# A change to a kernel

A Trainium2 kernel in Tile for eight cores. Each change is traced through the code before it is run; then its result is given, and at the end why.

## The inputs

From the reference program:

~~~python
D_MODEL = 1024
BATCH = 1
SEQ = 256
DEPTH = 2
N_MIXERS = 2
PLE_DIM = 256
FFN_HIDDEN = ((8 * D_MODEL // 3 + 255) // 256) * 256
DA_HEADS = 8
DA_HEAD_DIM = D_MODEL // (2 * DA_HEADS)
Q_BLOCK = 128
NA_HEADS = 16
NA_HEAD_DIM = D_MODEL // NA_HEADS
GRID_W = 64
NA_KR = 8
NA_KC = 16
NORM_EPS = 1e-6
SUBLN_EPS = 1e-5
DEPTH_2 = 1
N_META = 16
D_MIX = D_MODEL
HEAD_DIM = 64
D_ATTN = D_MIX // 2
N_ATTN_HEADS = D_ATTN // HEAD_DIM
D_CONV = D_MIX - D_ATTN
N_CONV_GROUPS = D_CONV // HEAD_DIM
CONV_WIDTH = 3
D_FF = 4 * D_MODEL
EPS = 1e-5
NEG_INF = -1e30
D_IN_PROJ = 3 * D_ATTN + N_ATTN_HEADS + 3 * D_CONV
_drawn_inputs = setup_float32
def setup_float32(seed=0):
    out = dict(first_inputs(seed))
    for name, value in second_inputs(seed + 1).items():
        if name != "x":
            out[name + "_2"] = value
    return out
def setup_float32(seed=0):
    import zlib
    import numpy as np
    out = dict(_drawn_inputs(seed))
    spreads = {}
    factors = {'norm_ple': 4.416,
     'da_lambda_k1': 8.0,
     'da_lambda_q2': 8.0,
     'out_norm_g_2': 3.834,
     'norm_mlp_g_2': 3.586,
     'final_norm_g_2': 2.697}
    for name, (base, spread) in spreads.items():
        noise = np.random.default_rng([zlib.crc32(name.encode()), seed]).standard_normal(out[name].shape)
        drawn = base * np.exp(spread * noise) if base else spread * noise
        out[name] = __import__('jax').numpy.asarray(drawn.astype(out[name].dtype))
    for name, factor in factors.items():
        out[name] = (out[name] * factor).astype(out[name].dtype)
    return out
def setup_inputs():
    return {k: jnp.asarray(v).astype(jnp.bfloat16) for k, v in setup_float32(0).items()}
~~~

## The kernel

This version passes the check below. Parts that the changes do not touch are left out, as marked.

~~~python
import math
import numpy as np
import ml_dtypes
import concourse.bass as bass
import concourse.tile as tile
from concourse import mybir
F32 = mybir.dt.float32
BF = mybir.dt.bfloat16
AF = mybir.ActivationFunctionType
ALU = mybir.AluOpType
AX = mybir.AxisListType
G8 = [list(range(8))]
C8 = ("core_a", "core_b", "hbm")
BIG = 1.0e30
# ... lines 15 to 26 left out
def _consts():
    q = np.arange(256)
    dist = np.abs(q[:, None] - q[None, :]).astype(np.float32) * 8.0
    dist = dist.reshape(2, 128, 256).transpose(1, 0, 2)
# ... lines 31 to 35 left out
    nam = np.where(ok, 0.0, -8.0 * BIG).astype(np.float32)
    nam = np.tile(nam, (2, 4))
# ... lines 38 to 41 left out
    ident = np.eye(128, dtype=np.float32)
    blk = np.zeros((128, 128), np.float32)
    blk[:64, :64] = 1
    blk[64:, 64:] = 1
    c = np.concatenate([ident, ident[::-1], blk, np.ones((128, 128), np.float32)], 1)
# ... lines 47 to 53 stand in the diff
    dist_np, slopes_np, nam_np, cm_np, c_np = _consts()
    dist_d = nc.inline_tensor(dist_np, name="dist_c")
    slopes_d = nc.inline_tensor(slopes_np, name="slopes_c")
    nam_d = nc.inline_tensor(nam_np, name="nam_c")
# ... lines 58 to 60 left out
    with ExitStack() as es:
        W = es.enter_context(tc.sbuf_pool(name="wts", bufs=1))
        A = es.enter_context(tc.sbuf_pool(name="act", bufs=1))
        T = es.enter_context(tc.sbuf_pool(name="tmp", bufs=1))
        RX = es.enter_context(tc.sbuf_pool(name="rxp", bufs=3))
        PS = es.enter_context(tc.psum_pool(name="ps", bufs=7))
        PSW = es.enter_context(tc.psum_pool(name="psw", bufs=1))
        es.enter_context(tc.manual_schedule(engines={E_.PE, E_.Activation, E_.DVE, E_.SP}))
        V, S_, P = nc.vector, nc.scalar, nc.tensor
        def ps(shape, dt=F32):
            t = PS.tile([128, 512 if dt == F32 else 1024], dt, name="ps", tag="ps")
            n = int(np.prod(shape[1:]))
            v = t[0:shape[0], 0:n]
            if len(shape) == 3:
                v = v.rearrange("p (a b) -> p a b", a=shape[1])
            return v
# ... lines 77 to 82 stand in the diff
        SYNC = mybir.DependencyInfo(mybir.DependencyClass.Sync, mybir.DependencyReason.DATA)
# ... lines 84 to 91 stand in the diff
        LNEXP = "natural_log_exp_and_others"
        gq = nc.gpsimd
        idt = A.tile([128, 128], BF, name="idt")
        gq.memset(idt[:], 0.0)
        gq.affine_select(out=idt[:], in_=idt[:], compare_op=ALU.not_equal, fill=1.0, base=0, pattern=[[-1, 128]], channel_multiplier=1)
        ident = idt[:]
        x_sb = A.tile([32, 1024], BF, name="x_sb")
        ld(x_sb[:], ins["x"][0])
# ... lines 100 to 105 stand in the diff
        ones_t = A.tile([128, 128], BF, name="ones_t")
        V.memset(ones_t[:], 1.0)
        ones = ones_t[:]
        one32 = A.tile([1, 1], F32, name="one32")
        V.memset(one32[:], 1.0)
        gA = A.tile([5, 128], BF, name="gA")
# ... lines 112 to 114 left out
        V.memset(gC[:], 0.0)
        eps6 = A.tile([128, 1], F32, name="eps6")
        gq.memset(eps6[:], 1e-6)
        eps5 = A.tile([128, 1], F32, name="eps5")
# ... lines 119 to 142 stand in the diff
            ld(p_sb[:], ins["p"][:, 0].rearrange("l t c -> t l c"))
        def small_b():
            ld(csb[:], c_d[:, 128:384])
            ld(gC[0:8, :], ins["norm_final"][:].rearrange("(k p) -> k p", p=128))
            for i, n in enumerate(["norm_mix_g_2", "norm_mlp_g_2"]):
                ld(gC[8 + 8 * i:16 + 8 * i, :], ins[n][0].rearrange("(k p) -> k p", p=128))
            ld(gC[24:32, :], ins["final_norm_g_2"][:].rearrange("(k p) -> k p", p=128))
            ld(gC[32:35, :], ins["na_b_qkv"][0].rearrange("(a b) -> a b", a=3)[:, bass.ds(pid * 128, 128)])
# ... lines 151 to 157 stand in the diff
                for i in range(2):
                    for r2 in range(2):
                        src = bass.AP(base.tensor, h * 465 + (7 - (2 * i + 1 - r2)) * 31 - 48, [[1, 64], [31, 4], [1, 64]])
                        ld(nabf[64 * r2:64 * r2 + 64, h, i, :].rearrange("p (a b) -> p a b", a=4), src)
# ... lines 162 to 165 left out
        wqkv, wo, wg, wu, wd, wpg, wpp = [], [], [], [], [], [], []
# ... lines 167 to 170 left out
        def qkv_part(t, src, i, n, after=None):
            sv = src[0, :, bass.ds(pid * 128 + 1024 * i, 128)].rearrange("(k p) c -> p k c", p=128)
            for j in range(8 // n):
                ld(t[:, n * j:n * j + n, 128 * i:128 * i + 128], sv[:, n * j:n * j + n, :], after)
        def load_o(l, src):
            t = wt(f"wo{l}", [128, 8, 1024])
# ... lines 177 to 198 stand in the diff
        wps = PSW.tile([128, 512], F32, name="wps")
        def warm(n, dep=None, w=256):
            r = wz[:] if dep is None else dep
            for _ in range(n):
                P.matmul(wps[:, 0:w], wz[:, 0:128], r[:, 0:w], start=True, stop=True)
        GN = {}
        def gains(src, n, nm):
            pt = ps([128, n], BF)
            P.transpose(pt, src, ident[0:n, 0:n])
            t = A.tile([128, n], F32, name=nm)
            V.tensor_copy(t[:], pt)
            return t
        def gbc(n, w, j=None):
            g = GN[n] if j is None else GN[n][:, 4 * j:4 * j + 4]
            return g.unsqueeze(2).to_broadcast([128, 8 if j is None else 4, w])
        def rsqrt(shape, ss, n, eps, tag=""):
            lnv = T.tile(shape, F32, name="lnv", tag=f"lnv{shape[1]}{tag}")
            S_.activation(lnv[:], ss, AF.Ln, bias=eps[:], scale=1.0 / n)
            rs = T.tile(shape, F32, name="rs", tag=f"rs{shape[1]}{tag}", bufs=2 if shape[1] == 32 else 1)
            S_.activation(rs[:], lnv[:], AF.Exp, scale=-0.5)
            return rs
        def flat(t):
            return t[:].rearrange("p k t -> p (k t)")
        def square(h3, tag, dve=False):
            sq = T.tile([128, 4, 32], BF, name="sq", tag=tag)
# ... lines 224 to 233 left out
        def scaled(h3, g, j, dt=BF, tag="hg"):
            hg = T.tile([128, 4, 32], dt, name="hg", tag=f"{tag}{j}", bufs=2 if tag == "hg" else 1)
            return hg, V.tensor_tensor(out=hg[:], in0=h3, in1=gbc(g, 32, j), op=ALU.mult)
        def preload():
            S_.preload_act_table_set(LNEXP)
        ncoll = [0]
        def xchg(items):
            i = ncoll[0]
# ... lines 242 to 248 stand in the diff
                    incs.append(cc.remote_dma_broadcast_einops(dsts[j][:], src, remote_sem=cc.sems[j], **{kind: pat}))
                for j, inc in enumerate(incs):
                    cc.wait_inc(cc.sems[j], inc, acquire=[dsts[j][:]])
            return dsts
        def gather(hg, rs, extra=()):
# ... lines 254 to 269 left out
        def residual(h, acc, name):
            hnew = A.tile([128, 4, 32], F32, name=name)
            V.tensor_tensor(out=hnew[:], in0=h, in1=acc, op=ALU.add)
            return hnew
        def rscol(rsb):
            acc = ps([128, 2])
# ... lines 276 to 282 stand in the diff
            V.tensor_scalar(out=d[:], in0=ident, scalar1=r, scalar2=None, op0=ALU.mult)
            return d
        def ttr(S, bias, w, mx, sc):
            ns = T.tile([128, 272], F32, name="ns", tag="ns", bufs=4)
            V.tensor_tensor_reduce(out=ns[:, 0:w], in0=S, in1=bias, op0=ALU.add, op1=ALU.min, scale=-sc, scalar=3.0e38, accum_out=mx)
            return ns
        def expo(ns, w, mx, sm=None):
            p_ = T.tile([128, 272], BF, name="p_", tag="p_", bufs=4)
            S_.activation(p_[:, 0:w], ns[:, 0:w], AF.Exp, bias=mx, scale=-1.0, **({} if sm is None else {"accum_out": sm}))
            return p_
        warm(6, None, 512)
        pt = ps([128, 8, 32], BF)
# ... lines 295 to 298 left out
        hg, sqs = [], []
        for j in range(2):
            t, last = scaled(pt[:, 4 * j:4 * j + 4, :], "mix0", j)
            hg.append(t)
# ... lines 303 to 317 stand in the diff
        wqkv.append(t)
        load_o(1, ins["na_w_o"])
        load_ffn(1)
        small_c()
        load_ple(1)
        w2 = wt("w2", [128, 8, 385])
# ... lines 324 to 340 left out
        ss = sumsq(sqs)
        rs = rsqrt([128, 32], ss, 1024, eps6)
        h = []
        for j in range(2):
            t = A.tile([128, 4, 32], F32, name=f"h0_{j}")
# ... lines 346 to 352 stand in the diff
            pt = ps([128, 2, 32], BF)
            for k in range(2):
                P.transpose(pt[:, k, :], p_sb[:, l, 128 * k:128 * k + 128], ident[0:32, 0:32])
            V.tensor_copy(pT[:, l], pt)
            acc = ps([128, 8, 32])
            for m in range(8):
                for k in range(2):
                    P.matmul(acc[:, m, :], wpp[l][:, k, 128 * m:128 * m + 128], pT[:, l, k, :], start=(k == 0), stop=(k == 1))
            t = A.tile([128, 8, 32], BF, name=f"pp{l}")
            V.tensor_copy(t[:], acc)
            pp.append(t)
        def qk_psum(l, ag):
            w = wqkv[l]
            accs = [ps([128, 256]), ps([128, 256])]
            for j in range(2):
# ... lines 368 to 378 stand in the diff
                for m in range(2):
# ... lines 380 to 385 stand in the diff
            for i in range(2):
# ... lines 387 to 427 stand in the diff
            def tr(i):
                V.reciprocal(rc[:, 2 * i:2 * i + 2], sm[:, 2 * i:2 * i + 2])
                d = [diag(rc[:, 2 * i:2 * i + 1])]
                nr1 = T.tile([128, 1], F32, name="nr1", tag="nr1", bufs=2)
                V.tensor_tensor(out=nr1[:], in0=rc[:, 2 * i + 1:2 * i + 2], in1=nlam[:], op=ALU.mult)
                d.append(diag(nr1[:]))
                for kt in range(2):
                    pt = ps([128, 128])
# ... lines 436 to 441 left out
            def pv(i):
# ... lines 443 to 445 left out
                sq = T.tile([128, 128], BF, name="osq", tag="osq", bufs=2)
                S_.activation(sq[:], o, AF.Square)
                return o, sq
            def head_ss(sq):
# ... lines 450 to 462 stand in the diff
            rs1 = rsqrt([128, 128], ss1, 128, eps5, "_1")
            V.scalar_tensor_tensor(out=os_[:, qs[1]], in0=o1, scalar=subg[:], in1=rs1[:], op0=ALU.mult, op1=ALU.mult)
            gtB = gains(gB[:], 32, "gtB")
            for i, n in enumerate(["ffn0", "ffn1", "ple0", "ple1"]):
                GN[n] = gtB[:, 8 * i:8 * i + 8]
            return os_
        def attn1(ag, rsb):
# ... lines 470 to 485 stand in the diff
                for m in range(2):
# ... lines 487 to 498 stand in the diff
            for i in range(2):
                for m in range(2):
                    pt = ps([128, 2, 128])
                    for kt in range(2):
                        P.matmul(pt[:, kt, :], pr[i, m][:, 128 * kt:128 * kt + 128], ident, start=True, stop=True)
                    if m == 0:
# ... lines 505 to 512 stand in the diff
                    ms = slice(64 * m, 64 * m + 64)
                    for kt in range(2):
                        P.matmul(s[ms, :], ones[:, 0:64], aT[:, m, kt, qs[i]], start=(kt == 0), stop=(kt == 1))
                for m in range(2):
# ... lines 517 to 525 stand in the diff
                self.g, self.dve, self.hg, self.sq, self.hs, self.tag = g, dve, [], [], [], tag
            def half(self, hj):
                j = len(self.hg)
                self.hs.append(hj)
                self.hg.append(scaled(hj[:], self.g, j, tag=self.tag)[0])
                if not self.dve:
                    self.sq.append(square(hj[:], f"sq{j}"))
            def squares(self):
                if self.dve:
                    self.sq = [square(hj[:], f"sq{j}", True) for j, hj in enumerate(self.hs)]
# ... lines 536 to 544 stand in the diff
                hs.append(residual(h[j][:], cols_half(orx, w, j), f"{name}{j}"))
# ... lines 546 to 552 stand in the diff
            def mm(m, k):
                n = kp[k]
                P.matmul(accs[m], wdn[0:n, k, 128 * m:128 * m + 128], acts[k], start=(k == 0), stop=(k == nk - 1))
# ... lines 556 to 558 left out
            for j in range(2):
                ys.append(T.tile([128, 8, 4, 32], BF, name="y", tag=f"y{j}"))
# ... lines 561 to 575 left out
            def total(j):
                acc = ps([128, 4, 32])
                af = acc.rearrange("p a b -> p (a b)")
                for s in range(8):
                    P.matmul(af, ident, r[j][:, s, :], start=(s == 0), stop=(s == 7))
                return acc
            return total
        def ffn(ag, rsb, l, fill):
# ... lines 584 to 604 left out
            for m in range(3):
                n = kp[m]
                acc = ps([n, 256])
                for j in range(2):
                    mmh(acc, lambda k: wu[l][:, k, 128 * m:128 * m + n], ag, j)
                if m == 1:
                    gate2(2)
# ... lines 612 to 618 stand in the diff
            hs, z = [], [ps([128, 4, 32]), ps([128, 4, 32])]
            def zpass(j, mh):
                for m in range(4):
                    mm = 4 * mh + m
# ... lines 623 to 660 stand in the diff
        ag, rsb = gather(nn.hg, rs)
# ... lines 662 to 679 stand in the diff
                P.transpose(pt[:, k, :], meta_sb[:, 128 * k:128 * k + 128], ident[0:16, 0:16])
            mh = T.tile([128, 8, 16], F32, name="mh", tag="mh")
# ... lines 682 to 700 stand in the diff
            V.tensor_tensor(out=t[:], in0=h[j][:], in1=gbc("final", 32, j), op=ALU.mult)
# ... lines 702 to 719 stand in the diff
        ag = [r[j][:].rearrange("p k r t -> p k (r t)") for j in range(2)]
        rsb = r[2][:, 0].rearrange("p r t -> p (r t)")
        rsk = r[2][:, 1].rearrange("p r t -> p (r t)")
# ... lines 723 to 735 left out
        fx = T.tile([128, 272], F32, name="fx", tag="fx")
        kc = T.tile([128, 272], BF, name="kc", tag="kc")
        z = T.tile([128, 272], F32, name="z", tag="z")
        v2 = T.tile([128, 3, 64], BF, name="v2", tag="v2")
        V.tensor_copy(fx[:, 0:16], accm[:, 0, :])
        V.tensor_copy(kc[:, 0:16], accm[:, 1, :])
        V.tensor_tensor(out=z[64:128, 0:16], in0=kc[64:128, 0:16], in1=accm[64:128, 2, :], op=ALU.mult)
# ... lines 743 to 747 left out
        acc_f, acc_b, acc_a, acc_u = (ps([128, 256]) for _ in range(4))
        for j in range(2):
            mmh(acc_f, wf, ag, j)
            mmh(acc_b, wb, ag, j)
# ... lines 752 to 772 stand in the diff
            kw = kws[i]
            S = ps([128, kw])
            P.matmul(S, qb[0:64, qs[i]], kc[0:64, 0:kw], start=True, stop=True)
# ... lines 776 to 827 stand in the diff
        for j in range(2):
            for m in range(2):
                mmh(accs[m], lambda k: wf1[:, k, 128 * m:128 * m + 128], ag, j)
# ... lines 831 to 837 left out
        total = down_rs(wf2, 4, [128] * 4, [act[:, m, :] for m in range(4)], lambda dep: warm(6, dep, 128))
# ... lines 839 to 848 left out
        for k in range(8):
            for j in range(4):
                P.matmul(ssc[32 * j:32 * j + 32, 0:1], sqs[k // 4][:, k % 4, :], ones[:, 0:1], start=(k == 0), stop=(k == 7),
                         tile_position=(0, 32 * j))
# ... lines 853 to 859 stand in the diff
~~~

## The check

Each version is built for the chip and then run in the instruction-level simulator with its race detector on. The run must end, and the outputs must be finite and agree with the reference within bounds. A version can fail by a data race, a semaphore race, a deadlock, NaN or inf, wrong values, a read of memory that it has not written, or a refusal by the build. The simulator fills memory that was never written with NaN and refuses most reads of bytes that still belong to an earlier tile. Tile gives a tile its slot at its first write; tiles of one tag take their slots in the order in which the code first writes them, while other ready work may be reordered; a deadlock over slots is found when the kernel is built.

## Change 1, to the kernel above

~~~diff
--- before.py
+++ after.py
@@ -47,7 +47,8 @@
     return (dist.astype(ml_dtypes.bfloat16), np.ascontiguousarray(slopes), nam.astype(ml_dtypes.bfloat16),
             cm.astype(ml_dtypes.bfloat16), c.astype(ml_dtypes.bfloat16))
 E_ = mybir.EngineType
-WIN = 6
+WIN = 4
+EARLY = 40
 def kernel(tc, ins, outs):
     nc = tc.nc
     out = outs[0]
@@ -77,6 +78,8 @@
         def wt(name, shape):
             if name[:2] == "wo" or name[:3] == "wpg":
                 return W.tile(shape, BF, name=name, tag="wo", bufs=3)
+            if name[:3] == "wpp":
+                return W.tile(shape, BF, name=name, tag=name, bufs=1)
             if name in ("wqkv0", "wqkv1", "w2"):
                 return W.tile(shape, BF, name=name, tag="wq", bufs=2)
             return W.tile(shape, BF, name=name)
@@ -84,8 +87,9 @@
         issued = []
         def ld(o, i, after=None):
             d = nc.sync.dma_start(out=o, in_=i)
-            if len(issued) >= WIN:
-                tc.add_manual_dep(d.ins, issued[-WIN].ins.name, SYNC, reason="load window")
+            win = WIN if len(issued) > EARLY else 7
+            if len(issued) >= win:
+                tc.add_manual_dep(d.ins, issued[-win].ins.name, SYNC, reason="load window")
             if after is not None:
                 tc.add_manual_dep(d.ins, after.ins.name, SYNC, reason="behind the send")
             issued.append(d)
@@ -100,6 +104,8 @@
         g1 = A.tile([16, 128], BF, name="g1")
         S_.dma_start(out=g1[:], in_=ins["norm_mix"][:, :].rearrange("l (k p) -> (l k) p", p=128))
         S_.preload_act_table_set(LNEXP)
+        dist = A.tile([128, 2, 256], BF, name="dist")
+        S_.dma_start(out=dist[:], in_=dist_d[:, :, :])
         pid = nc.sync.partition_id()
         wz = A.tile([128, 512], BF, name="wz")
         V.memset(wz[:], 0.0)
@@ -119,24 +125,23 @@
         gq.memset(eps5[:], 1e-5)
         ones32 = A.tile([64, 128], F32, name="ones32")
         gq.memset(ones32[:], 1.0)
+        eps56 = A.tile([128, 1], F32, name="eps56")
+        gq.memset(eps56[:], 1e-11)
+        for i, n in enumerate(["da_lambda_q1", "da_lambda_k1", "da_lambda_q2", "da_lambda_k2"]):
+            gq.dma_start(out=gA[1 + i:2 + i, 0:64], in_=ins[n][0:1, :])
+        gq.dma_start(out=gA[0:1, :], in_=ins["da_subln"][0:1, :])
         csb = A.tile([128, 256], BF, name="csb")
         rident, blk = csb[:, 0:128], csb[:, 128:256]
         slope = A.tile([128, 1], F32, name="slope")
-        dist = A.tile([128, 2, 256], BF, name="dist")
         bff = A.tile([128, 1], F32, name="bff")
         bfb = A.tile([128, 1], BF, name="bfb")
-        bvb = A.tile([128, 128], BF, name="bvb")
+        bqb = A.tile([128, 128], BF, name="bqb")
         p_sb = A.tile([32, 2, 256], BF, name="p_sb")
         meta_sb = A.tile([16, 1024], BF, name="meta_sb")
         nam = A.tile([128, 256], BF, name="nam")
         cm = A.tile([128, 2, 272], BF, name="cm")
         nabf = A.tile([128, 2, 2, 256], BF, name="nabf")
         def small_0():
-            ld(slope[:], slopes_d[bass.ds(pid, 1), :, :].rearrange("a p b -> (a p) b"))
-            ld(dist[:], dist_d[:, :, :])
-            for i, n in enumerate(["da_lambda_q1", "da_lambda_k1", "da_lambda_q2", "da_lambda_k2"]):
-                ld(gA[1 + i:2 + i, 0:64], ins[n][0:1, :])
-            ld(gA[0:1, :], ins["da_subln"][0:1, :])
             for i, n in [(0, "norm_ffn"), (1, "norm_ple")]:
                 ld(gB[16 * i:16 * i + 16, :], ins[n][:, :].rearrange("l (k p) -> (l k) p", p=128))
         def small_a():
@@ -151,7 +156,6 @@
             ld(gC[35:36, :].rearrange("p (a b) -> p a b", a=2),
                ins["out_norm_g_2"][0].rearrange("(a b) -> a b", a=2)[:, bass.ds(pid * 64, 64)].unsqueeze(0))
             ld(gC[36:39, 64:128], ins["conv_w_2"][0, :, bass.ds(pid * 64, 64)])
-            ld(bvb[:], ins["na_b_qkv"][0:1, bass.ds(pid * 128 + 2048, 128)].to_broadcast([128, 128]))
             ld(nam[:], nam_d[:, :])
             base = ins["na_rpb"][0, 0, 0:1, 0:1]
             for h in range(2):
@@ -177,22 +181,30 @@
             rows(t, src[0].rearrange("(k p) c -> p k c", p=128), 8)
             wo.append(t)
         def load_ffn(l):
+            load_gu(l)
+            load_wpp(l)
+            load_wd(l)
+        def load_gu(l):
             for lst, nm, src in ((wg, "wg", ins["ffn_w_gate"]), (wu, "wu", ins["ffn_w_up"])):
                 t = wt(f"{nm}{l}", [128, 8, 352])
                 sv = src[l].rearrange("(k p) c -> p k c", p=128)
                 for j in range(4):
                     ld(t[:, 2 * j:2 * j + 2, :], sv[:, 2 * j:2 * j + 2, :])
                 lst.append(t)
+        def load_wd(l):
             t = wt(f"wd{l}", [128, 3, 1024])
             for k in range(3):
                 n = 128 if k < 2 else 96
                 for j in range(2):
                     ld(t[0:n, k, 512 * j:512 * j + 512], ins["ffn_w_down"][l, 128 * k:128 * k + n, 512 * j:512 * j + 512])
             wd.append(t)
-        def load_ple(l):
+        def load_wpp(l):
+            if l == 0:
+                small_a()
             t = wt(f"wpp{l}", [128, 2, 1024])
             rows(t, ins["ple_w_proj"][l].rearrange("(k p) c -> p k c", p=128), 2)
             wpp.append(t)
+        def load_ple(l):
             t = wt(f"wpg{l}", [128, 8, 1024])
             rows(t, ins["ple_w_gate"][l].rearrange("(k p) c -> p k c", p=128), 8)
             wpg.append(t)
@@ -242,7 +254,10 @@
             ncoll[0] += 1
             dsts = []
             for j, (src, shape, dt, tag, kind, pat) in enumerate(items):
-                dsts.append(RX.tile(shape, dt, name=f"rx{i}_{j}", tag=tag, bufs={"half": 4, "rs": 2, "rsk": 1, "small": 2, "big": 1}[tag]))
+                if tag[:3] == "wpp":
+                    dsts.append(W.tile(shape, dt, name=f"rx{i}_{j}", tag=tag, bufs=1))
+                    continue
+                dsts.append(RX.tile(shape, dt, name=f"rx{i}_{j}", tag=tag, bufs={"half": 4, "rs": 2, "rsk": 1, "small": 2}[tag]))
             with tc.collective(replica_groups=G8, shared_outs=[d[:] for d in dsts], sems=len(items)) as cc:
                 incs = []
                 for j, (src, shape, dt, tag, kind, pat) in enumerate(items):
@@ -276,7 +291,7 @@
             for tt in range(2):
                 P.matmul(acc[:, tt:tt + 1], rsb[0:1, 128 * tt:128 * tt + 128], one32[:], start=True, stop=True)
             t = T.tile([128, 2], F32, name="rsc", tag="rsc")
-            V.tensor_copy(t[:], acc)
+            S_.copy(t[:], acc)
             return t
         def diag(r):
             d = T.tile([128, 128], BF, name="dg", tag="dg", bufs=4)
@@ -303,15 +318,15 @@
             sqs.append(square(pt[:, 4 * j:4 * j + 4, :], f"sq{j}"))
         t = wt("wqkv0", [128, 8, 384])
         qkv_part(t, ins["da_w_qkv"], 0, 4)
+        ld(slope[:], slopes_d[bass.ds(pid, 1), :, :].rearrange("a p b -> (a p) b"))
         qkv_part(t, ins["da_w_qkv"], 1, 4)
         qkv_part(t, ins["da_w_qkv"], 2, 4, last)
         wqkv.append(t)
         small_0()
         load_o(0, ins["da_w_o"])
         load_ffn(0)
-        small_a()
+        small_b()
         load_ple(0)
-        small_b()
         t = wt("wqkv1", [128, 8, 384])
         for i in range(3):
             qkv_part(t, ins["na_w_qkv"], i, 2)
@@ -346,7 +361,22 @@
             V.tensor_copy(t[:], pt[:, 4 * j:4 * j + 4, :])
             h.append(t)
         ag, rsb = gather(hg, rs)
-        warm(8, flat(hg[1]), 128)
+        gtA = gains(gA[:], 5, "gtA")
+        lamp32 = A.tile([64, 2], F32, name="lamp32")
+        V.tensor_tensor(out=lamp32[:, 0:1], in0=gtA[0:64, 1:2], in1=gtA[0:64, 2:3], op=ALU.mult)
+        V.tensor_tensor(out=lamp32[:, 1:2], in0=gtA[0:64, 3:4], in1=gtA[0:64, 4:5], op=ALU.mult)
+        lps = ps([128, 2])
+        P.matmul(lps, ones32[:], lamp32[:], start=True, stop=True)
+        lame = A.tile([128, 2], F32, name="lame")
+        S_.activation(lame[:], lps, AF.Exp)
+        subg = A.tile([128, 1], F32, name="subg")
+        lam_init = 0.8 - 0.6 * math.exp(-0.3 * 0)
+        V.tensor_scalar(out=subg[:], in0=gtA[:, 0:1], scalar1=1.0 - lam_init, scalar2=None, op0=ALU.mult)
+        nlam = A.tile([128, 1], F32, name="nlam")
+        V.scalar_tensor_tensor(out=nlam[:], in0=lame[:, 1:2], scalar=-lam_init, in1=lame[:, 0:1], op0=ALU.add, op1=ALU.subtract)
+        ali = A.tile([128, 2, 256], BF, name="ali")
+        V.tensor_scalar(out=ali[:], in0=dist[:], scalar1=slope[:], scalar2=None, op0=ALU.mult)
+        warm(4, flat(hg[1]), 128)
         pT = A.tile([128, 2, 2, 32], BF, name="pT")
         pp = []
         def ple_pre(l):
@@ -368,11 +398,6 @@
                 for i in range(2):
                     mmh(accs[i], lambda k: w[:, k, 128 * i:128 * i + 128], ag, j)
             return accs
-        def v_psum(l, ag, tt):
-            acc = ps([128, 128])
-            for k in range(8):
-                P.matmul(acc, ag[k // 4][:, k % 4, 128 * tt:128 * tt + 128], wqkv[l][:, k, 256:384], start=(k == 0), stop=(k == 7))
-            return acc
         def scores(q, k_):
             Ss = {}
             for i in range(2):
@@ -380,6 +405,14 @@
                     Ss[i, m] = ps([128, 256])
                     P.matmul(Ss[i, m], q[64 * m:64 * m + 64, 128 * i:128 * i + 128], k_[64 * m:64 * m + 64, :], start=True, stop=True)
             return Ss
+        def values(l, ag, rc_):
+            acc = ps([128, 2, 128])
+            for tt in range(2):
+                for k in range(8):
+                    P.matmul(acc[:, tt, :], ag[k // 4][:, k % 4, 128 * tt:128 * tt + 128], wqkv[l][:, k, 256:384], start=(k == 0), stop=(k == 7))
+            v = T.tile([128, 2, 128], BF, name="v", tag="v")
+            V.tensor_tensor(out=v[:], in0=acc, in1=rc_[:].unsqueeze(2).to_broadcast([128, 2, 128]), op=ALU.mult)
+            return v
         def attn0(ag, rsb):
             accs = qk_psum(0, ag)
             qk = []
@@ -387,41 +420,19 @@
                 sb = T.tile([128, 256], BF, name="qk", tag=f"qk{i}")
                 V.tensor_tensor(out=sb[:], in0=accs[i], in1=rsb, op=ALU.mult)
                 qk.append(sb)
-            gtA = gains(gA[:], 5, "gtA")
-            lamp32 = A.tile([64, 2], F32, name="lamp32")
-            warm(2, wz)
+            rc_ = rscol(rsb)
+            warm(3, wz)
             Ss = scores(*qk)
-            ali = A.tile([128, 2, 256], BF, name="ali")
-            V.tensor_scalar(out=ali[:, 0], in0=dist[:, 0], scalar1=slope[:], scalar2=None, op0=ALU.mult)
             mx = T.tile([128, 4], F32, name="mx", tag="mx")
             sm = T.tile([128, 4], F32, name="sm", tag="sm")
             rc = T.tile([128, 4], F32, name="rc", tag="rc")
             pr = {}
-            def soft(i, m):
-                c = 2 * i + m
-                ns = ttr(Ss[i, m], ali[:, i, :], 256, mx[:, c:c + 1], 0.125)
-                pr[i, m] = expo(ns, 256, mx[:, c:c + 1], sm[:, c:c + 1])
-            soft(0, 0)
-            soft(0, 1)
-            V.tensor_scalar(out=ali[:, 1], in0=dist[:, 1], scalar1=slope[:], scalar2=None, op0=ALU.mult)
-            soft(1, 0)
-            soft(1, 1)
-            V.tensor_tensor(out=lamp32[:, 0:1], in0=gtA[0:64, 1:2], in1=gtA[0:64, 2:3], op=ALU.mult)
-            V.tensor_tensor(out=lamp32[:, 1:2], in0=gtA[0:64, 3:4], in1=gtA[0:64, 4:5], op=ALU.mult)
-            vacc = [v_psum(0, ag, tt) for tt in range(2)]
-            lps = ps([128, 2])
-            P.matmul(lps, ones32[:], lamp32[:], start=True, stop=True)
-            rc_ = rscol(rsb)
-            lame = A.tile([128, 2], F32, name="lame")
-            S_.activation(lame[:], lps, AF.Exp)
-            subg = A.tile([128, 1], F32, name="subg")
-            lam_init = 0.8 - 0.6 * math.exp(-0.3 * 0)
-            V.tensor_scalar(out=subg[:], in0=gtA[:, 0:1], scalar1=1.0 - lam_init, scalar2=None, op0=ALU.mult)
-            nlam = A.tile([128, 1], F32, name="nlam")
-            V.scalar_tensor_tensor(out=nlam[:], in0=lame[:, 1:2], scalar=-lam_init, in1=lame[:, 0:1], op0=ALU.add, op1=ALU.subtract)
-            v = T.tile([128, 2, 128], BF, name="v", tag="v")
-            for tt in range(2):
-                S_.activation(v[:, tt, :], vacc[tt], AF.Copy, scale=rc_[:, tt:tt + 1])
+            for i in range(2):
+                for m in range(2):
+                    c = 2 * i + m
+                    ns = ttr(Ss[i, m], ali[:, i, :], 256, mx[:, c:c + 1], 0.125)
+                    pr[i, m] = expo(ns, 256, mx[:, c:c + 1], sm[:, c:c + 1])
+            v = values(0, ag, rc_)
             aT = T.tile([128, 2, 2, 256], BF, name="aT", tag="aT")
             os_ = T.tile([128, 256], BF, name="os", tag="os")
             qs = [slice(0, 128), slice(128, 256)]
@@ -450,13 +461,14 @@
                 ss = ps([128, 128])
                 P.matmul(ss, ones, sq[:], start=True, stop=True)
                 return ss
-            warm(8, flat(v))
+            warm(8, qk[1], 128)
             tr(0)
             o0, sq0 = pv(0)
+            warm(3, qk[1], 128)
             tr(1)
-            warm(4, flat(v))
+            ss0 = head_ss(sq0)
+            warm(3, qk[1], 128)
             o1, sq1 = pv(1)
-            ss0 = head_ss(sq0)
             rs0 = rsqrt([128, 128], ss0, 128, eps5, "_0")
             ss1 = head_ss(sq1)
             V.scalar_tensor_tensor(out=os_[:, qs[0]], in0=o0, scalar=subg[:], in1=rs0[:], op0=ALU.mult, op1=ALU.mult)
@@ -470,16 +482,19 @@
             accs = qk_psum(1, ag)
             qk = []
             for i in range(2):
-                tmp = T.tile([128, 256], F32, name="qkf", tag="e", bufs=3)
-                V.tensor_tensor(out=tmp[:], in0=accs[i], in1=rsb, op=ALU.mult)
                 sb = T.tile([128, 256], BF, name="qk", tag=f"qk{i}")
-                if i == 0:
-                    S_.activation(sb[:], tmp[:], AF.Identity, bias=gtC[:, 32:33])
-                else:
-                    V.tensor_scalar(out=sb[:], in0=tmp[:], scalar1=gtC[:, 33:34], scalar2=None, op0=ALU.add)
+                V.tensor_tensor(out=sb[:], in0=accs[i], in1=rsb, op=ALU.mult)
                 qk.append(sb)
-            vacc = [v_psum(1, ag, 0)]
-            Ss = scores(*qk)
+            q, k_ = qk
+            rc_ = rscol(rsb)
+            warm(3, wz)
+            Ss = {}
+            for i in range(2):
+                for m in range(2):
+                    Ss[i, m] = ps([128, 256])
+                    ms = slice(64 * m, 64 * m + 64)
+                    P.matmul(Ss[i, m], q[ms, 128 * i:128 * i + 128], k_[ms, :], start=True, stop=False)
+                    P.matmul(Ss[i, m], bqb[ms, :], k_[ms, :], start=False, stop=True)
             mx = T.tile([128, 4], F32, name="mx", tag="mx")
             pr = {}
             for i in range(2):
@@ -487,12 +502,8 @@
                     c = 2 * i + m
                     ns = ttr(Ss[i, m], nab[:, m, i, :], 256, mx[:, c:c + 1], 0.125)
                     pr[i, m] = expo(ns, 256, mx[:, c:c + 1])
-            vacc.append(v_psum(1, ag, 1))
-            rc_ = rscol(rsb)
-            v = T.tile([128, 2, 128], BF, name="v", tag="v")
-            for tt in range(2):
-                V.scalar_tensor_tensor(out=v[:, tt, :], in0=vacc[tt], scalar=rc_[:, tt:tt + 1], in1=bvb[:], op0=ALU.mult, op1=ALU.add)
-            warm(6, qk[1][:])
+            v = values(1, ag, rc_)
+            warm(6, k_, 128)
             aT = T.tile([128, 2, 2, 256], BF, name="aT", tag="aT")
             os_ = T.tile([128, 256], BF, name="os", tag="os")
             qs = [slice(0, 128), slice(128, 256)]
@@ -505,8 +516,7 @@
                         V.tensor_copy(aT[:, m, :, qs[i]], pt)
                     else:
                         S_.copy(aT[:, m, :, qs[i]], pt)
-                    warm(1, qk[1][:])
-            os = []
+                    warm(2, k_, 128)
             for i in range(2):
                 o, s = ps([128, 128]), ps([128, 128])
                 for m in range(2):
@@ -517,9 +527,12 @@
                     ms = slice(64 * m, 64 * m + 64)
                     for kt in range(2):
                         P.matmul(o[ms, :], v[:, kt, ms], aT[:, m, kt, qs[i]], start=(kt == 0), stop=(kt == 1))
-                r = T.tile([128, 128], F32, name="rcp", tag="rs128_0")
-                V.reciprocal(r[:], s)
-                V.tensor_tensor(out=os_[:, qs[i]], in0=o, in1=r[:], op=ALU.mult)
+                r = T.tile([128, 128], F32, name="rcp", tag=f"rs128_{i}")
+                S_.activation(r[:], s, AF.Ln)
+                S_.activation(r[:], r[:], AF.Exp, scale=-1.0)
+                ob = T.tile([128, 128], F32, name="ob", tag=f"lnv128_{i}")
+                V.tensor_tensor(out=ob[:], in0=o, in1=r[:], op=ALU.mult)
+                V.tensor_scalar(out=os_[:, qs[i]], in0=ob[:], scalar1=gtC[:, 34:35], scalar2=None, op0=ALU.add)
             return os_
         class Norm:
             def __init__(self, g, dve=False, tag="hg"):
@@ -536,9 +549,9 @@
             def scale(self, eps):
                 self.squares()
                 return rsqrt([128, 32], sumsq(self.sq), 1024, eps)
-        def oproj_norm(h, os_, w, g, eps, name):
+        def oproj_norm(h, os_, w, g, eps, name, fill=None):
             (orx,) = xchg([(os_[:].rearrange("p (s t) -> p s t", s=8), [128, 8, 32], BF, "small", "rearrange", "R p S f -> S p R f")])
-            warm(6, os_[:])
+            warm(6, os_[:], 128)
             n = Norm(g)
             hs = []
             for j in range(2):
@@ -546,7 +559,10 @@
                 n.half(hs[j])
             rs = n.scale(eps)
             ag, rsb = gather(n.hg, rs)
-            warm(8, flat(n.hg[1]), 128)
+            if fill:
+                fill(flat(n.hg[1]))
+            else:
+                warm(8, flat(n.hg[1]), 128)
             return hs, ag, rsb
         def down_rs(wdn, nk, kp, acts, fill):
             ys, accs = [], {}
@@ -612,7 +628,8 @@
                 V.tensor_tensor(out=act[0:n, m, :], in0=es[m][0:n], in1=acc, op=ALU.mult)
                 acts.append(act[0:n, m, :])
             total = down_rs(wd[l], 3, kp, acts, fill)
-            preload()
+            if l == 0:
+                preload()
             return total
         def ple(h, total, l, g):
             n = Norm(f"ple{l}")
@@ -623,38 +640,56 @@
                     for k in range(4):
                         P.matmul(z[mh][:, m, :], wpg[l][:, 4 * j + k, 128 * mm:128 * mm + 128], n.hg[j][:, k, :],
                                  start=(j == 0 and k == 0 and m == 0), stop=(j == 1 and k == 3 and m == 3))
+            accs = [total(0), total(1)]
             for j in range(2):
-                hs.append(residual(h[j][:], total(j), f"hf{l}{j}"))
+                hs.append(residual(h[j][:], accs[j], f"hf{l}{j}"))
                 n.half(hs[j])
-                if j == 0:
-                    zpass(0, 0)
-                    zpass(0, 1)
+            zpass(0, 0)
+            zpass(0, 1)
             ss = sumsq(n.sq)
             zpass(1, 0)
             zpass(1, 1)
+            warm(6, flat(n.hg[1]), 128)
             rs = rsqrt([128, 32], ss, 1024, eps6)
             es = []
             for j in range(2):
                 zr = T.tile([128, 4, 32], F32, name="zr", tag=f"zr{j}")
                 V.tensor_tensor(out=zr[:], in0=z[j], in1=rs[:].unsqueeze(1).to_broadcast([128, 4, 32]), op=ALU.mult)
+                V.tensor_scalar(out=zr[:], in0=zr[:], scalar1=-80.0, scalar2=None, op0=ALU.max)
+                es.append(zr)
+            sg = []
+            for j in range(2):
+                S_.activation(es[j][:], es[j][:], AF.Exp, scale=-1.0)
+                S_.activation(es[j][:], es[j][:], AF.Ln, bias=1.0)
                 e = T.tile([128, 4, 32], BF, name="ple", tag=f"ple{j}")
-                S_.activation(e[:], zr[:], AF.Sigmoid)
-                es.append(e)
-            preload()
-            nn = Norm(g, dve=True)
+                S_.activation(e[:], es[j][:], AF.Exp, scale=-1.0)
+                sg.append(e)
+            warm(6, flat(n.hg[1]), 128)
+            nn = Norm(g)
             out_ = []
             for j in range(2):
-                V.tensor_tensor(out=es[j][:], in0=es[j][:], in1=pp[l][:, 4 * j:4 * j + 4, :], op=ALU.mult)
+                V.tensor_tensor(out=sg[j][:], in0=sg[j][:], in1=pp[l][:, 4 * j:4 * j + 4, :], op=ALU.mult)
                 t = A.tile([128, 4, 32], F32, name=f"hp{l}{j}")
-                V.tensor_tensor(out=t[:], in0=hs[j][:], in1=es[j][:], op=ALU.add)
+                V.tensor_tensor(out=t[:], in0=hs[j][:], in1=sg[j][:], op=ALU.add)
                 out_.append(t)
-                nn.half(t) if g else None
+                nn.half(t)
             return out_, nn
+        def fillp(l):
+            def f(dep):
+                warm(2, dep, 128)
+                ple_pre(l)
+                warm(2, dep, 128)
+            return f
         os_ = attn0(ag, rsb)
-        h, ag, rsb = oproj_norm(h, os_, wo[0], "ffn0", eps6, "ha0")
+        h, ag, rsb = oproj_norm(h, os_, wo[0], "ffn0", eps6, "ha0", fillp(0))
+        nab = A.tile([128, 2, 2, 256], BF, name="nab")
+        gts = []
         def fill0(dep):
-            ple_pre(0)
-            warm(4, dep, 128)
+            for hh in range(2):
+                for i in range(2):
+                    pt = ps([128, 256])
+                    P.matmul(pt, rident, nabf[:, hh, i, :], start=True, stop=True)
+                    V.scalar_tensor_tensor(out=nab[:, hh, i, :], in0=pt, scalar=8.0, in1=nam[:], op0=ALU.mult, op1=ALU.add)
         total = ffn(ag, rsb, 0, fill0)
         h, nn = ple(h, total, 0, "mix1")
         rs = nn.scale(eps6)
@@ -662,18 +697,15 @@
         gtC = gains(gC[:], 39, "gtC")
         for i, n in enumerate(["final", "mix2", "mlp2", "final2"]):
             GN[n] = gtC[:, 8 * i:8 * i + 8]
-        nab = A.tile([128, 2, 2, 256], BF, name="nab")
-        for hh in range(2):
-            for i in range(2):
-                pt = ps([128, 256])
-                P.matmul(pt, rident, nabf[:, hh, i, :], start=True, stop=True)
-                V.scalar_tensor_tensor(out=nab[:, hh, i, :], in0=pt, scalar=8.0, in1=nam[:], op0=ALU.mult, op1=ALU.add)
-        warm(4, flat(nn.hg[1]), 128)
+        V.tensor_copy(bqb[:], gtC[:, 32:33].to_broadcast([128, 128]))
+        gfm = A.tile([128, 8], F32, name="gfm")
+        V.tensor_tensor(out=gfm[:], in0=GN["final"], in1=GN["mix2"], op=ALU.mult)
+        GN["fm"] = gfm[:]
+        warm(8, flat(nn.hg[1]), 128)
         os_ = attn1(ag, rsb)
-        h, ag, rsb = oproj_norm(h, os_, wo[1], "ffn1", eps6, "ha1")
+        h, ag, rsb = oproj_norm(h, os_, wo[1], "ffn1", eps6, "ha1", fillp(1))
         mn = T.tile([128, 8, 16], BF, name="mn", tag="mn")
         def fill1(dep):
-            ple_pre(1)
             V.tensor_copy(bff[:], bfb[:])
             pt = ps([128, 8, 16], BF)
             for k in range(8):
@@ -682,19 +714,15 @@
             V.tensor_copy(mh[:], pt)
             sq = T.tile([128, 8, 16], BF, name="msq", tag="msq")
             V.tensor_tensor(out=sq[:], in0=mh[:], in1=mh[:], op=ALU.mult)
+            V.tensor_tensor(out=mh[:], in0=mh[:], in1=gbc("mix2", 16), op=ALU.mult)
             ss = ps([128, 16])
             for k in range(8):
                 P.matmul(ss, ones, sq[:, k, :], start=(k == 0), stop=(k == 7))
             preload()
             rsm = rsqrt([128, 16], ss, 1024, eps5)
-            V.tensor_tensor(out=mh[:], in0=mh[:], in1=gbc("mix2", 16), op=ALU.mult)
-            V.tensor_tensor(out=mn[:], in0=mh[:], in1=rsm[:].unsqueeze(1).to_broadcast([128, 8, 16]), op=ALU.mult)
+            gq.tensor_tensor(out=mn[:], in0=mh[:], in1=rsm[:].unsqueeze(1).to_broadcast([128, 8, 16]), op=ALU.mult)
         total = ffn(ag, rsb, 1, fill1)
-        gfm = A.tile([128, 8], F32, name="gfm")
-        V.tensor_tensor(out=gfm[:], in0=GN["final"], in1=GN["mix2"], op=ALU.mult)
-        GN["fm"] = gfm[:]
         h, nn = ple(h, total, 1, "fm")
-        nn.squares()
         hf, sqb = [], []
         for j in range(2):
             t = A.tile([128, 4, 32], F32, name=f"hfin{j}")
@@ -702,18 +730,16 @@
             hf.append(t)
             sqb.append(square(t[:], f"sqb{j}"))
         ss1, ss2 = sumsq(nn.sq), sumsq(sqb)
-        ln1 = T.tile([128, 32], F32, name="ln1", tag="ln1")
-        S_.activation(ln1[:], ss1, AF.Ln, bias=eps6[:], scale=1.0 / 1024)
-        rsq = T.tile([128, 32], F32, name="rsq", tag="rsq")
-        S_.activation(rsq[:], ln1[:], AF.Exp, scale=-1.0)
-        rs1 = T.tile([128, 32], F32, name="rs1", tag="rs1")
-        S_.activation(rs1[:], ln1[:], AF.Exp, scale=-0.5)
-        V.tensor_tensor(out=rsq[:], in0=rsq[:], in1=ss2, op=ALU.mult)
-        rs2 = rsqrt([128, 32], rsq[:], 1024, eps5)
+        es1 = T.tile([128, 32], F32, name="es1", tag="rsq")
+        S_.mul(es1[:], ss1, 1e-5)
+        V.tensor_tensor(out=es1[:], in0=es1[:], in1=ss2, op=ALU.add)
+        lnx = T.tile([128, 32], F32, name="lnx", tag="ln1")
+        S_.activation(lnx[:], es1[:], AF.Ln, bias=eps56[:], scale=1.0 / 1024)
         rsx = T.tile([128, 2, 32], F32, name="rsx", tag="rsx")
-        V.tensor_tensor(out=rsx[:, 0, :], in0=rs2[:], in1=rs1[:], op=ALU.mult)
+        S_.activation(rsx[:, 0, :], lnx[:], AF.Exp, scale=-0.5)
         V.tensor_copy(rsx[0:64, 1, :], rsx[0:64, 0, :])
-        V.tensor_tensor(out=rsx[64:128, 1, :], in0=rsx[64:128, 0, :], in1=rsx[64:128, 0, :], op=ALU.mult)
+        S_.activation(rsx[64:128, 1, :], lnx[64:128, :], AF.Exp, scale=-1.0)
+        rs1 = rsqrt([128, 32], ss1, 1024, eps6)
         its = [(nn.hg[j][:], [128, 4, 8, 32], BF, "half", "repeat", "R p k t -> S p k R t") for j in range(2)]
         its.append((rsx[:], [128, 2, 8, 32], F32, "rsk", "repeat", "R p a t -> S p a R t"))
         r = xchg(its)
@@ -752,21 +778,29 @@
         for dst, w in ((acc_a, wa), (acc_u[64:128], wuu)):
             for j in range(2):
                 mmh(dst, w, ag, j)
+        rc_ = rscol(rsb)
+        vacc = ps([128, 2, 64])
+        for tt in range(2):
+            for k in range(8):
+                P.matmul(vacc[:, tt, :], ag[k // 4][:, k % 4, 128 * tt:128 * tt + 128], w2[:, k, 256:320], start=(k == 0), stop=(k == 7))
         V.tensor_tensor(out=fx[:, 16:272], in0=acc_f, in1=rsb, op=ALU.mult)
         ax = T.tile([128, 272], F32, name="ax", tag="ax")
         S_.activation(ax[:], fx[:], AF.Abs, bias=bff[:])
-        V.tensor_scalar(out=fx[:], in0=fx[:], scalar1=bff[:], scalar2=0.0, op0=ALU.add, op1=ALU.min)
+        xf = T.tile([128, 272], F32, name="xf", tag="xf")
+        V.tensor_scalar(out=xf[:], in0=fx[:], scalar1=bff[:], scalar2=0.0, op0=ALU.add, op1=ALU.min)
         S_.activation(ax[:], ax[:], AF.Exp, scale=-1.0)
         S_.activation(ax[:], ax[:], AF.Ln, bias=1.0)
         V.tensor_tensor(out=kc[:, 16:272], in0=acc_b, in1=rsk, op=ALU.mult)
+        V.tensor_tensor(out=xf[:], in0=ax[:], in1=xf[:], op=ALU.subtract)
+        ncum = T.tile([128, 272], F32, name="ncum", tag="ncum")
+        V.tensor_tensor_scan(out=ncum[:], data0=xf[:], data1=xf[:], initial=0.0, op0=ALU.add, op1=ALU.bypass)
         qb = T.tile([128, 256], BF, name="qb", tag="qk0")
         V.tensor_tensor(out=qb[:], in0=acc_a, in1=rsb, op=ALU.mult)
-        V.tensor_tensor(out=fx[:], in0=ax[:], in1=fx[:], op=ALU.subtract)
-        ncum = T.tile([128, 272], F32, name="ncum", tag="ncum")
-        V.tensor_tensor_scan(out=ncum[:], data0=fx[:], data1=fx[:], initial=0.0, op0=ALU.add, op1=ALU.bypass)
+        for tt in range(2):
+            S_.activation(v2[:, tt, :], vacc[:, tt, :], AF.Copy, scale=rc_[:, tt:tt + 1])
         cb = T.tile([128, 2, 272], F32, name="cb", tag="cb")
         kws = [144, 272]
-        Ss, prs = [], []
+        prs = []
         mx = T.tile([128, 4], F32, name="mx", tag="mx")
         qs = [slice(0, 128), slice(128, 256)]
         for i in range(2):
@@ -776,52 +810,57 @@
             V.scalar_tensor_tensor(out=cb[:, i, 0:kw], in0=ncum[:, 0:kw], scalar=8.0, in1=cm[:, i, 0:kw], op0=ALU.mult, op1=ALU.add)
             ns = ttr(S, cb[:, i, 0:kw], kw, mx[:, i:i + 1], 0.125)
             prs.append(expo(ns, kw, mx[:, i:i + 1]))
-        rc_ = rscol(rsb)
-        for tt in range(2):
-            acc = ps([128, 64])
-            for k in range(8):
-                P.matmul(acc, ag[k // 4][:, k % 4, 128 * tt:128 * tt + 128], w2[:, k, 256:320], start=(k == 0), stop=(k == 7))
-            S_.activation(v2[:, tt, :], acc, AF.Copy, scale=rc_[:, tt:tt + 1])
+        warm(6, qb[:], 128)
         y2 = T.tile([128, 256], F32, name="y2", tag="y2")
         cv = T.tile([128, 256], F32, name="cv", tag="cv")
-        V.tensor_tensor(out=z[64:128, 16:272], in0=kc[64:128, 16:272], in1=acc_u[64:128, :], op=ALU.mult)
-        V.tensor_scalar(out=cv[64:128, :], in0=z[64:128, 14:270], scalar1=gtC[64:128, 36:37], scalar2=None, op0=ALU.mult)
-        def conv(j):
-            V.scalar_tensor_tensor(out=cv[64:128, :], in0=z[64:128, 14 + j:270 + j], scalar=gtC[64:128, 36 + j:37 + j],
-                                   in1=cv[64:128, :], op0=ALU.mult, op1=ALU.add)
+        os_ = T.tile([128, 256], BF, name="os", tag="os")
+        lo, hi = slice(0, 64), slice(64, 128)
+        V.tensor_tensor(out=z[hi, 16:272], in0=kc[hi, 16:272], in1=acc_u[hi, :], op=ALU.mult)
+        V.tensor_scalar(out=cv[hi, :], in0=z[hi, 14:270], scalar1=gtC[hi, 36:37], scalar2=None, op0=ALU.mult)
+        for j in (1, 2):
+            V.scalar_tensor_tensor(out=cv[hi, :], in0=z[hi, 14 + j:270 + j], scalar=gtC[hi, 36 + j:37 + j],
+                                   in1=cv[hi, :], op0=ALU.mult, op1=ALU.add)
+        V.tensor_tensor(out=y2[hi, :], in0=cv[hi, :], in1=qb[hi, :], op=ALU.mult)
         aT = T.tile([128, 2, 2, 256], BF, name="aT", tag="aT")
         aTm = T.tile([16, 256], BF, name="aTm", tag="aTm")
-        os_ = T.tile([128, 256], BF, name="os", tag="os")
-        warm(6, qb[:])
         pts = []
         for i in range(2):
             pt = ps([128, 3, 128])
             P.matmul(pt[0:16, 2, :], prs[i][:, 0:16], ident, start=True, stop=True)
             for kt in range(i + 1):
                 P.matmul(pt[:, kt, :], prs[i][:, 16 + 128 * kt:144 + 128 * kt], ident, start=True, stop=True)
+            S_.copy(aT[:, 0, 0:i + 1, qs[i]], pt[:, 0:i + 1, :])
             S_.copy(aTm[:, qs[i]], pt[0:16, 2, :])
-            (V.tensor_copy if i else S_.copy)(aT[:, 0, 0:i + 1, qs[i]], pt[:, 0:i + 1, :])
-        conv(1)
-        rsn = []
+            warm(3, qb[:], 128)
+        sqc = T.tile([128, 256], BF, name="sqc", tag="sqc")
+        os = []
         for i in range(2):
             o, s = ps([64, 128]), ps([64, 128])
             for dst, vv in ((s, lambda n, kt: ones[0:n, 0:64]), (o, lambda n, kt: v2[0:n, kt, :])):
                 P.matmul(dst, vv(16, 2), aTm[:, qs[i]], start=True, stop=False)
                 for kt in range(i + 1):
                     P.matmul(dst, vv(128, kt), aT[:, 0, kt, qs[i]], start=False, stop=(kt == i))
-            r_ = T.tile([64, 128], F32, name="rcp", tag=f"rcp{i}")
-            V.reciprocal(r_[:], s)
-            V.tensor_tensor(out=y2[0:64, qs[i]], in0=o, in1=r_[:], op=ALU.mult)
-            if i == 0:
-                conv(2)
-                V.tensor_tensor(out=y2[64:128, :], in0=cv[64:128, :], in1=qb[64:128, :], op=ALU.mult)
-            sq = T.tile([128, 128], BF, name="osq", tag="osq", bufs=2)
-            S_.activation(sq[:], y2[:, qs[i]], AF.Square)
-            ss = ps([128, 128])
-            P.matmul(ss, blk, sq[:], start=True, stop=True)
-            rsn.append(rsqrt([128, 128], ss, 64, eps5, f"_{i}"))
+            es2 = T.tile([64, 128], BF, name="es2", tag=f"es2{i}")
+            S_.activation(es2[:], s, AF.Square, scale=(64.0 * 1e-5) ** 0.5)
+            S_.activation(sqc[lo, qs[i]], o, AF.Square)
+            os.append((o, es2))
+        S_.activation(sqc[hi, :], y2[hi, :], AF.Square)
+        rsn = []
         for i in range(2):
-            V.scalar_tensor_tensor(out=os_[:, qs[i]], in0=y2[:, qs[i]], scalar=gtC[:, 35:36], in1=rsn[i][:], op0=ALU.mult, op1=ALU.mult)
+            o, es2 = os[i]
+            ss = ps([64, 128])
+            P.matmul(ss, ones[lo, 0:64], sqc[lo, qs[i]], start=True, stop=False)
+            P.matmul(ss, ident[lo, 0:64], es2[:], start=False, stop=True)
+            rs = T.tile([64, 128], F32, name="rsh", tag=f"rs128_{i}")
+            S_.activation(rs[:], ss, AF.Ln, scale=1.0 / 64)
+            S_.activation(rs[:], rs[:], AF.Exp, scale=-0.5)
+            V.scalar_tensor_tensor(out=os_[lo, qs[i]], in0=o, scalar=gtC[lo, 35:36], in1=rs[:], op0=ALU.mult, op1=ALU.mult)
+        ssc_ = ps([128, 256])
+        P.matmul(ssc_, blk[hi, :], sqc[hi, :], start=True, stop=True)
+        rsc2 = T.tile([128, 256], F32, name="rsc2", tag="ax")
+        S_.activation(rsc2[hi, :], ssc_[hi, :], AF.Ln, bias=eps5[hi, :], scale=1.0 / 64)
+        S_.activation(rsc2[hi, :], rsc2[hi, :], AF.Exp, scale=-0.5)
+        V.scalar_tensor_tensor(out=os_[hi, :], in0=y2[hi, :], scalar=gtC[hi, 35:36], in1=rsc2[hi, :], op0=ALU.mult, op1=ALU.mult)
         h, ag, rsb = oproj_norm(h, os_, wo[2], "mlp2", eps5, "h2a")
         act = T.tile([128, 4, 256], BF, name="act2", tag="act2")
         accs = [ps([128, 256]) for _ in range(4)]
@@ -853,7 +892,8 @@
         rsf = rsqrt([128, 1], ssc[:, 0:1], 1024, eps5)
         ot = T.tile([128, 256], BF, name="ot", tag="ot")
         V.tensor_scalar(out=ot[:], in0=po.rearrange("p a b -> p (a b)"), scalar1=rsf[:], scalar2=None, op0=ALU.mult)
-        (orx,) = xchg([(ot[:], [128, 8, 256], BF, "big", "repeat", "R p f -> S p R f")])
+        orx = xchg([(ot[64 * a:64 * a + 64, :], [64, 8, 256], BF, f"wpp{a}", "repeat", "R p f -> S p R f") for a in range(2)])
         for j in range(4):
             eng = nc.sync if j % 2 == 0 else nc.scalar
-            eng.dma_start(out=out[0, :, 256 * j:256 * j + 256].rearrange("(r t) c -> t r c", t=32), in_=orx[32 * j:32 * j + 32, :, :])
+            eng.dma_start(out=out[0, :, 256 * j:256 * j + 256].rearrange("(r t) c -> t r c", t=32),
+                          in_=orx[j // 2][32 * (j % 2):32 * (j % 2) + 32, :, :])
~~~

### Trace

1. The hunks, in order.
- `WIN` 6 to 4, with window 7 for the first DMAs. `wpp*` is given its own tag with bufs=1 explicitly. `dist` is loaded from the Activation queue.
- `gA` rows are loaded by gpsimd DMA. `eps56` is new; `bvb` becomes `bqb`. Slope, `small_a` and `small_b` loads move, and `load_ffn`/`load_ple` are split.
- `xchg` may place its output in `W` under `wpp0`/`wpp1`. `rscol` evacuates on ScalarE.
- The lambda and `ali` work moves ahead of `attn0`. `values` merges two V banks into one.
- `attn1` drops the k bias, adds the q bias by matmul and the v bias at the output. Its reciprocals become Ln/Exp.
- `ple` computes sigmoid from Exp/Ln; `ple_pre` and `nab` move. The final double norm, second-block attention and last exchange are rewritten.

2. Load window. With `len(issued)` at 7, `issued[-7]` is index 0. At 40 the window is still 7; at 41, `issued[-4]` is index 37. Every edge points at an earlier DMA on the same in-order issue queue, so no cycle comes from it.

3. Slots in `W`. Tag `wo` order: wo0, wpg0, wo1, wpg1, and so on, as before. wpg1 needs wo0 released; that comes from the first `oproj_norm`, whose operands (wqkv0, wo0) are issued earlier. Tag `wq`: w2 waits for wqkv0, read only in `attn0`. `ple_pre(1)` now runs before ffn1 and needs wpp1, issued inside `load_ffn(1)`, before wpg1. `ple_pre(0)` needs `p_sb`, loaded by `small_a` inside `load_wpp(0)`. No cycle.

4. Moved reads. `gtA` reads `gA`: rows 1 to 4 get columns 0:64 and row 0 gets 128. The clearing of `gA` columns 64:128 lies in left-out lines. `ali` reads `dist` and `slope`, both loaded earlier in program order. `nab` in `fill0` reads `rident` (`ld(csb...)` in `small_b`), `nabf` and `nam`, all issued by `small_b` before wpg0. `gfm` reads `GN["final"]`, set just above.

5. Does `values` break accumulation? `acc` [128,2,128] fp32 is 1 KiB in one bank. The tt=0 group ends after k=7; the tt=1 start clears has_written bits, not data, as the Trainium skill's PSUM page states. tt=0 is already complete and survives. The multiply has one PSUM input plus an SBUF broadcast: legal.

6. PSUM slots in `attn0`/`attn1`. Two accs, one rscol, four scores make 7; the `values` bank reuses the first acc, freed by the `qk` multiply, which waits on none of the later banks. rscol's bank is freed by `S_.copy`. Closed.

7. Dropping the k bias. The term q·bk is constant over the keys of a row, and softmax removes it. `bqb[ms,:]` has value bq[d] in each of 128 columns, from `gtC[:, 32:33]` (row 32 of `gC`); as lhsT against `k_` it yields bq·k for all 128 queries. Both matmuls of a group use the same 64 rows and one bank, start then stop. The v bias: rows of p/s sum to one, so adding `gtC[:, 34:35]` on partition d after the division is exact. `s` is at least about 1, because the row maximum gives exp(0), so Ln is safe.

8. Sigmoid. z is clamped at -80, so exp(80) is about 5.5e34, finite in fp32. Then exp(-ln(1+e^-z)) is the sigmoid. In-place activations are elementwise. Large positive z gives ln(1)=0, result 1. The removed preload follows a Sigmoid that no longer exists. For l=1, `fill1` still calls `preload()`, and a preload carries no data.

9. `Norm(g)` without dve. `half` now appends to `self.sq`; tags sq0/sq1 have one buffer, and the earlier squares are read by `sumsq(n.sq)` before `nn.half(t)`. After ple(1), `sumsq(nn.sq)` has two entries, and removing `nn.squares()` is harmless. `warm` on `n.hg[1]` precedes the two-buffer reuse.

10. Double norm. The wanted square is 1/(ss2/n + 1e-5·(ss1/n + 1e-6)). The code forms (1e-5·ss1 + ss2)/1024 + 1e-11, the same. `es1` add reads one PSUM operand. `rsx[64:128,1]` is Exp(-lnx), the square of the factor. `rs1` now lies in tag rs32 with two buffers. Could a later tile of the tag have to wait for its residual use? Only one later [128,32] rsqrt appears, in mlp2's `n.scale`; it takes the other slot, and the following one is [128,1]. Closed, though `rs1`'s reads are left out.

11. acc_f, acc_b, acc_a, acc_u, rscol, vacc are six banks, S0 a seventh; S1 can take the bank released by the `fx` read, which precedes the `qb` multiply on VectorE. `xf` has its own tile, so `fx` is not clobbered while Abs reads it. `kc` and `ncum` are written before `cb` reads them.

12. Fused head norm. o/s · (Σo²/(64s²)+eps)^-½ equals o/√(Σo²/64+eps·s²). `es2` is 64·1e-5·s²; `ident[lo,0:64]` adds it once per row, and Ln scales by 1/64. Correct. For the convolution half `blk[hi,:]` has ones in columns 64:128, so `ssc_[hi]` holds the 64-row sum. `rsc2` reuses `ax`, last read by the `xf` subtract; only `hi` is written and read. The lower half of `y2` is no longer written; is it still read? `sqc[lo]` comes from `o` and `os_[lo]` from `o`, so no. `os_` gets lo,0:128, lo,128:256 and hi: complete.

13. Banks there: o0, s0, o1, s1, two ss, ssc_ are seven; each s is freed by its Square before ScalarE needs any ss. No circular wait.

14. `gq.tensor_tensor` for `mn`: mh, rsm and mn are all SBUF, so the PSUM ban does not apply. The pool operation depends on ScalarE's rsm, which does not wait on the exchange result. The engine used by the collective is not named in `xchg`.

15. Last exchange. Each [64,8,256] bf16 tile is 4096 bytes per partition, equal to wpp's [128,2,1024]. Last reads of wpp0/wpp1 are the `ple_pre` matmuls; the tile release and the shared-output handshake guard remote writes. Row groups: j=0,1 read `orx[0]` at 0 and 32; j=2,3 read `orx[1]`, filled from `ot[64:128]`. Correct. Source and destination start partitions differ for a=1; the Trainium skill does not say this is barred for a DMA.

16. Space. The "big" tag (4096 bytes per buffer) goes, as do both second-block `rcp` tiles. Added are `xf` at 1088 bytes, `sqc` at 512, two `es2` at 256 and small ones. Net shrink.

17. No fault found. The riskiest new access is the remote write into the `wpp` slots; `tc.collective(... shared_outs=...)` with the tile release closes it. Second is `rs1` in rs32, closed by the tile release. The forecast is that the version should pass.

Verdict before the run: it passes the check (chance of passing: 79 in 100).

### Result

The version passed the check.

## Why change 1 passed

A near version was refused by the build:

~~~text
ValueError: Not enough space for pool "rxp" with 21 kb per partition, max_allocated=0 in MemoryType.SB. There was 18 kb per partition left
Pool allocated at kernel.py:74
~~~

From that version to this one:

~~~diff
--- before.py
+++ after.py
@@ -79,4 +79,6 @@
             if name[:2] == "wo" or name[:3] == "wpg":
                 return W.tile(shape, BF, name=name, tag="wo", bufs=3)
+            if name[:3] == "wpp":
+                return W.tile(shape, BF, name=name, tag=name, bufs=1)
             if name in ("wqkv0", "wqkv1", "w2"):
                 return W.tile(shape, BF, name=name, tag="wq", bufs=2)
@@ -253,4 +255,7 @@
             dsts = []
             for j, (src, shape, dt, tag, kind, pat) in enumerate(items):
+                if tag[:3] == "wpp":
+                    dsts.append(W.tile(shape, dt, name=f"rx{i}_{j}", tag=tag, bufs=1))
+                    continue
                 dsts.append(RX.tile(shape, dt, name=f"rx{i}_{j}", tag=tag, bufs={"half": 4, "rs": 2, "rsk": 1, "small": 2}[tag]))
             with tc.collective(replica_groups=G8, shared_outs=[d[:] for d in dsts], sems=len(items)) as cc:
@@ -888,5 +893,5 @@
         ot = T.tile([128, 256], BF, name="ot", tag="ot")
         V.tensor_scalar(out=ot[:], in0=po.rearrange("p a b -> p (a b)"), scalar1=rsf[:], scalar2=None, op0=ALU.mult)
-        orx = xchg([(ot[64 * a:64 * a + 64, :], [64, 8, 256], BF, "half", "repeat", "R p f -> S p R f") for a in range(2)])
+        orx = xchg([(ot[64 * a:64 * a + 64, :], [64, 8, 256], BF, f"wpp{a}", "repeat", "R p f -> S p R f") for a in range(2)])
         for j in range(4):
             eng = nc.sync if j % 2 == 0 else nc.scalar
~~~

The easiest place to break was SBUF space in the last exchange. Each of its tiles, `[64, 8, 256]` in bf16, takes 8·256·2 = 4096 bytes per partition. The `half` tiles, `[128, 4, 8, 32]` in bf16, take 2048. The near version put the output under `"half"`, and a tag's slots are sized to its largest tile. Four slots therefore grew from 8 KiB to 16 KiB.

With `rsk` at 2 KiB and two `small` slots at 512 bytes each, that makes 19 KiB. Two `rs` slots at a likely 1 KiB each (their shape is left out) give the message's "21 kb", against "18 kb" left. Without the growth the same sum is 13 KiB, which fits.

The passing lines are `f"wpp{a}"` and `W.tile(shape, dt, name=f"rx{i}_{j}", tag=tag, bufs=1)`. They reuse two weight slots whose `[128, 2, 1024]` bf16 tiles are also 4096 bytes, so nothing grows. The `tag=name` in `wt` and the `tag=tag` in `xchg` name the same tags. The contents are dead by then: `ple_pre(0)` and `ple_pre(1)` read them last, long before. `cc.wait_inc(..., acquire=[dsts[j][:]])` holds the output DMAs' reads until the pushes arrive.

The deciding rule, that a tag's slots take the size of its largest tile, comes from Tile, and the message agrees with it.

The trace in hindsight. The forecast was right. Steps 15 and 16 decided it: 4096 bytes match the `wpp` tile, and the `big` slot of 4096 bytes goes. They did not weigh the neighbouring choice of `half`, where four slots would have doubled. Step 11 has one slip that changes nothing: `cb` is formed from `ncum` and `cm`, while `kc` is read by the score matmuls; both are written before their reads. Step 4 rested on left-out lines for the clearing of `gA` and step 10 for the reads of `rs1`; step 14 left open the collective's engine, which `xchg` does not name. Step 15 assumed the handshake that guards remote writes into a reused slot. For this checker the result settles these doubts, and the differing start partitions of source and destination as well; behaviour on a chip is not run.

To carry over. When an exchange output moves to another pool tag, multiply the largest tile of that tag by its buffer count and add up the pool. When it borrows a weight's slot, compare bytes per partition and find the last read of the old contents.
